# A change to a kernel

A Trainium2 kernel in raw Bass. Each change is traced through the code before it is run; then its result is given, and at the end why.

## The inputs

From the reference program:

~~~python
D_MODEL = 1024
BATCH = 1
SEQ = 256
DEPTH = 1
GRID_W = 64
CTX_LEN = 256
RET_HEADS = 8
RET_QK_DIM = 128
RET_V_DIM = 256
RET_QK = RET_HEADS * RET_QK_DIM
RET_V = RET_HEADS * RET_V_DIM
RET_CHUNK = 128
ROPE_BASE = 10000.0
CONV_DIM = D_MODEL
CONV_WIDTH = 31
N_BRANCHES = 2
N_GROUPS = 4
EXPERTS_PER_GROUP = 8
N_EXPERTS = N_GROUPS * EXPERTS_PER_GROUP
EXPERT_TOP_K = 2
EXPERT_FF = 512
LN_EPS = 1e-5
ALPHA = (2.0 * DEPTH) ** 0.25
BETA = (8.0 * DEPTH) ** -0.25
Q_OFF = 0
K_OFF = Q_OFF + RET_QK
V_OFF = K_OFF + RET_QK
G_OFF = V_OFF + RET_V
GLU_OFF = G_OFF + RET_V
GATE_OFF = GLU_OFF + 2 * CONV_DIM
IN_COLS = GATE_OFF + N_BRANCHES * D_MODEL
DEPTH_2 = 2
N_MIXERS = 2
RMS_EPS = 1e-6
GMLP_EXPAND = 2
GMLP_WIDTH = GMLP_EXPAND * D_MODEL
GMLP_CHUNK = 128
GMLP_GROUPS = 8
GMLP_GROUP_WIDTH = GMLP_WIDTH // GMLP_GROUPS
HEAD_DIM = 64
HEADS_PER_GROUP = D_MODEL // HEAD_DIM
DILATED_GROUPS = ((128, 1), (512, 4), (2048, 16))
N_DIL_GROUPS = len(DILATED_GROUPS)
def setup_inputs(seed=0):
    out = dict(first_inputs(seed))
    for name, value in second_inputs(seed + 1).items():
        if name != "x":
            out[name + "_2"] = value
    return out
def setup_inputs(seed=0):
    import zlib
    import numpy as np
    out = dict(_drawn_inputs(seed))
    spreads = {}
    factors = {'b_ada': 5.249,
     'b_in': 8.0,
     'conv_dw_b': 8.0,
     'conv_ln_g': 26.051,
     'conv_ln_b': 49.476,
     'b_conv_out': 32.61,
     'b_mix_out': 21.913,
     'b_router_grp': 22.998,
     'b_router_exp': 28.041,
     'a_ln_b_2': 5.443,
     'ret_decay_fwd': 3.601,
     'ret_decay_bwd': 3.572,
     'ln1_b': 2.957,
     'ln2_b': 3.235}
    for name, (base, spread) in spreads.items():
        noise = np.random.default_rng([zlib.crc32(name.encode()), seed]).standard_normal(out[name].shape)
        drawn = base * np.exp(spread * noise) if base else spread * noise
        out[name] = __import__('jax').numpy.asarray(drawn.astype(out[name].dtype))
    for name, factor in factors.items():
        out[name] = (out[name] * factor).astype(out[name].dtype)
    return out
~~~

## The kernel

This version passes the check below. Parts that the changes do not touch are left out, as marked.

~~~python
from contextlib import ExitStack
import numpy as np
import concourse.bass as bass
from concourse import mybir
F32 = mybir.dt.float32
F32R = mybir.dt.float32r
BF16 = mybir.dt.bfloat16
ALU = mybir.AluOpType
ACT = mybir.ActivationFunctionType
AX_X = mybir.AxisListType.X
P = 128
T = 256
NT = T // P
D = 1024
KC = D // P
W = 512
HALF_K = 512
UC = HALF_K // P
H = 8
DK = 128
DV = 256
TAPS = 31
PAD = TAPS // 2
NG, NEG = 4, 8
NE = NG * NEG
FF = 512
SLOTS = 64
ROUNDS = T // SLOTS
HEADS = 16
HD = 64
DIL = 3
# ... lines 32 to 35 left out
ARENA = 53200 - RING * UC * W
FLAG_AT = 16512
RING_AT = FLAG_AT + 32
ARENA_AT = RING_AT + 4 * RING * UC * W
# ... lines 40 to 42 left out
GATE, UP, DOWN = 0, 1, 2
CLASSES = 3
PER_ROUND = 6 * NE
RING2 = 4
HI1 = RING - RING2
AUXN = 4
BIAS_ROWS = {"in": 0, "tail": 20, "conv": 28, "mix": 30}
# ... lines 50 to 59 left out
ADA_COPIES = [0, 2, 1, 3]
IN_COLS = {"glu": GLU, "k": KCOLS, "v": VCOLS, "q": QCOLS, "g": GCOLS, "gate": GATECOLS}
# ... lines 62 to 68 stand in the diff
BIDX = [0, 0, 1, 1, 0, 1] * 3 + [0, 1]
def attention_slots():
    steps = {t: [] for t in range(20)}
    for g, first in ((0, 3), (1, 9)):
        for c in range(4):
            for stage, name in ((2, "values"), (1, "turn"), (0, "scores")):
                steps[first + c + stage].append((name, g, c))
# ... lines 76 to 84 left out
def build(nc, a, out):
    with ExitStack() as ctx:
        sems = {}
        def S(name):
            if name not in sems:
                sems[name] = ctx.enter_context(nc.semaphore(name))
            return sems[name]
        arena = nc.alloc_sbuf_tensor_at("arena", [P, ARENA], F32, offset=ARENA_AT)
        at = [0]
        def carve(*shape, on=None):
            n = int(np.prod(shape))
            o = at[0] if on is None else on
            if on is None:
                at[0] += n
                assert at[0] <= ARENA, at[0]
            v = arena[:, o:o + n]
            if len(shape) == 2:
                v = v.rearrange("p (a b) -> p a b", a=shape[0])
            if len(shape) == 3:
                v = v.rearrange("p (a b c) -> p a b c", a=shape[0], b=shape[1])
            if len(shape) == 4:
                v = v.rearrange("p (a b c d) -> p a b c d", a=shape[0], b=shape[1], c=shape[2])
            return v, o
        def single_pass(name, *shape, on=None):
            return nc.alloc_sbuf_tensor_at(name, [P] + list(shape), F32R, offset=RING_AT if on is None else ARENA_AT + 4 * on)
        ring = nc.alloc_sbuf_tensor_at("ring", [P, RING, UC, W], F32, offset=RING_AT)
# ... lines 111 to 114 left out
        _, o_ml = carve(2048)
        z_pad, o_zp = carve(KC, T + 2 * PAD)
        tmp, o_tmp = carve(6, W)
        qT, o_qT = carve(H, T)
        kT, o_kT = carve(H, T)
# ... lines 120 to 122 left out
        v_ctx, o_vc = carve(NT, H * DV)
        consts, o_cn = carve(3 * NT * T + 2 * T + 2 * NT * P + 4 * NT * HD + DIL * 2 * P + P)
        small, o_sm = carve(836)
        conv, _ = carve(KC, T, on=o_ml)
        cz, _ = carve(NT, D, on=o_zp)
        z_tok, _ = carve(2, NT, W, on=o_S + 2048)
        roped, _ = carve(2, NT, W, on=o_XT2)
        o_lo, _ = carve(NT, 4 * DV, on=o_kc)
        o_hi, _ = carve(NT, 4 * DV, on=o_XT2)
        sg, _ = carve(NT, H * DV, on=o_vc)
        gates, _ = carve(NT, 2048, on=o_v)
        mod_tail, _ = carve(2048, on=o_ml)
        gate_f, _ = carve(D, on=o_kT + D)
        uT, _ = carve(16, T, on=o_v)
        x_ctx, _ = carve(NT, D, on=o_vc)
        x_first, _ = carve(NT, D, on=o_zp)
        ada_place = {(0, 0): ring[:, RING2 - 1]}
        for key, on in (((2, 0), o_vc), ((0, 1), o_vc + 2048), ((2, 1), o_kc), ((1, 0), o_S), ((1, 1), o_S + 2048), ((3, 0), o_XT2), ((3, 1), o_ml)):
            ada_place[key] = carve(UC, W, on=on)[0]
        rows16 = arena[0:32, o_tmp:o_tmp + P]
        bias_raw, _ = carve(W, on=o_tmp + 2048)
        bias_cols, _ = carve(36, on=o_tmp + 512)
        b_cols, _ = carve(2 * KC, on=o_tmp + 560)
        rows32 = arena[0:32, o_tmp + 1024:o_tmp + 2048]
        o = o_cn
# ... lines 148 to 165 left out
        la, _ = carve(3, 2 * H, on=o_qT + 2 * W)
# ... lines 167 to 193 left out
        first = {}
        at_unit = {}
        def stream_unit(name, w, c, t, j):
            at_unit[name, t, j] = len(units)
            units.append(w[HALF_K * j:HALF_K * (j + 1), W * c:W * (c + 1)])
        def stream(name, w, cols, nk):
            first[name] = len(units)
# ... lines 201 to 208 left out
        for name, t, j in OUT_ORDER:
            w = {"ret": "w_ret_out", "tail": "w_ada", "conv": "w_conv_out", "mix": "w_mix_out"}[name]
            stream_unit(name, a[w][0], 4 + t if name == "tail" else t, t, j)
        n_before = len(units)
        first["moe"] = n_before
# ... lines 214 to 218 left out
        first["b_out"] = len(units)
        for j in range(2):
            for t in range(2):
# ... lines 222 to 228 stand in the diff
        n_whole = len(whole)
        def part_of(n):
            if n < n_before:
                m = split.index(n)
                return m, w_hi2[m % HI1]
            i = n - first["a"]
            return n - n_moe - n_whole, w_hi_ahead[i] if i < AHEAD else w_hi2[(i - AHEAD) % HI]
        by_vector = split + [first["a"] + 2, first["a"] + 3, first["b"] + 2, first["b_out"]]
        by_pool = [n for n in range(first["a"], len(units)) if n not in by_vector]
        def remainder_ready(eng, n):
            if n in by_vector:
                eng.wait_ge(S("w_lo_vector"), by_vector.index(n) + 1)
            else:
                eng.wait_ge(S("w_lo_full"), by_pool.index(n) + 1)
        def end_of(name, t, nk=2):
            return at_unit[name, t, nk - 1] + 1
# ... lines 245 to 247 left out
        def bring(key, vec, unit):
            row_of[key] = len(rows)
            rows.append(vec)
            row_after.setdefault(unit, []).append(len(rows) - 1)
# ... lines 252 to 290 left out
        for c in range(2):
            bring(("conv_g", c), vec("conv_ln_g", c), at_unit["gate", 2, 1])
            bring(("conv_b", c), vec("conv_ln_b", c), at_unit["gate", 2, 1])
# ... lines 294 to 297 left out
        for t in range(2):
            take_main(("mix", t))
        for key in (("retT", 2), ("retT", 3), ("tail", 0), ("tail", 1), ("tail", 2), ("tail", 3), ("cvT", 0), ("cvT", 1), ("tail", 4), ("mT", 0),
                    ("tail", 5), ("mT", 1), ("tail", 6), ("tail", 7)):
            take_side(key)
        for c in range(2):
            bring(("ln1_g", c), vec("ln1_g", c), at_unit["conv", 1, 1])
        for tt in range(NT):
# ... lines 306 to 335 left out
        for tt in range(NT):
            take(("bT", tt), 2 + tt)
        slots = attention_slots()
        for t in range(20):
# ... lines 340 to 342 left out
            for act, g, c in slots[t]:
# ... lines 344 to 352 left out
        for c in range(2):
            bring(("post1", c), vec("norm_post_2", c, 1), first["b_out"] + 3)
        leads = [("retT", c) for c in range(4)] + [(name, c) for name, n in (("cvT", 2), ("mT", 2), ("aT", 2), ("yT", 4), ("bT", 2), ("oT", 2)) for c in range(n)]
# ... lines 356 to 363 left out
        def pair_evacuated(eng, key):
            p, k = plan[key]
            eng.wait_ge(S("pair_free%d" % p), k)
        def freed(ins, key):
            ins.then_inc(S("pair_free%d" % plan[key][0]), 1)
        def buf(key):
            return pair(plan[key][0])
        def heads_T(t, tt):
            return slice(4 * t, 4 * t + 4), slice(P * tt, P * (tt + 1))
        free0 = o_XT2 + 2048
        b_qT, _ = carve(2, KC, T, on=o_XT)
        b_kT, _ = carve(2, KC, T, on=free0)
        b_v, _ = carve(NT, D, on=free0 + 4096)
        b_acc, _ = carve(DIL, NT, HEADS, HD, on=free0 + 6144)
        b_z, _ = carve(NT, D, on=free0 + 12288)
        b_p, _ = carve(4, 384, on=free0 + 14336)
        b_pT, _ = carve(2, 4, 384, on=free0 + 15872)
        b_t2, _ = carve(NT, W, on=free0 + 18944)
        b_rope, _ = carve(2, NT, W, on=free0 + 19968)
        b_nm, _ = carve(DIL, NT, HEADS, on=o_sm)
        b_s, _ = carve(DIL, NT, HEADS, on=o_sm + 96)
        b_e, _ = carve(DIL, NT, HEADS, on=o_sm + 192)
        b_q, _ = carve(NT, HEADS, on=o_sm + 288)
        a_v, _ = carve(NT, 2048, on=free0)
        a_u, _ = carve(NT, 2048, on=free0 + 4096)
        a_z, _ = carve(NT, 2048, on=free0 + 8192)
        a_ws, _ = carve(KC, P, on=free0 + 12288)
        a_wsT, _ = carve(KC, P, on=free0 + 13312)
        a_tri, _ = carve(P, on=free0 + 14336)
        a_bs, _ = carve(KC, on=free0 + 14336 + P)
        a_bsr = arena[0:KC, free0 + 14600:free0 + 14600 + P]
        y2, _ = carve(NT, D, on=free0 + 6144)
# ... lines 396 to 399 left out
        ot_hi = single_pass("ot_hi", KC, T, on=o_XT)
        ot_lo = single_pass("ot_lo", KC, T, on=o_XT + KC * T)
        w_hi2 = [single_pass("w_hi2_%d" % i, UC, W, on=(RING2 + i - RING) * UC * W) for i in range(2)]
        w_hi2.append(single_pass("w_hi2_2", UC, W, on=free0 + 24064))
        w_hi_ahead = [single_pass("w_hi_ahead%d" % i, UC, W, on=on) for i, on in enumerate((o_v, o_v + 2048))]
        ln2_g, _ = carve(D, on=free0 + 6144)
        ln2_b, _ = carve(D, on=free0 + 7168)
        pre0, _ = carve(D, on=o_bias - 512)
        x_pre1, _ = carve(NT, D, on=free0 + 15600)
        gain1, _ = carve(2, W, on=free0 + 17648)
        h1, _ = carve(NT, D, on=free0 + 19696)
        squares, _ = carve(4, NT)
        row_scale, _ = carve(2, NT)
        w_lo2 = single_pass("w_lo2", RING2, UC, W)
        ut_lo = [single_pass("ut_lo_lat", KC, T, on=o_x), single_pass("ut_lo_ctx", KC, T, on=o_cn)]
        bias_parts = single_pass("bias_parts", W, on=o_bias)
        bias_lead = single_pass("bias_lead", W, on=o_tmp + 2560)
        hot = single_pass("hot", 32, on=o_la)
        rt_lo = single_pass("rt_lo", 16, T, on=o_qT)
# ... lines 419 to 425 stand in the diff
        selw, _ = carve(NT, 2, SLOTS, on=free0 + 5120)
        selT = single_pass("selT", T, on=free0 + 5376)
        slot_weight, _ = carve(2, on=free0 + 5696)
        weighted, _ = carve(T, on=free0 + 5700)
        hT, _ = carve(FF // P, SLOTS, on=free0 + 8704)
        gate_act, _ = carve(FF // P, SLOTS, on=o_cn + 2048)
        gate_up_out, _ = carve(FF, on=free0 + 8192)
        ye_hi = single_pass("ye_hi", W, on=free0 + 9216)
        ye_lo = single_pass("ye_lo", W, on=free0 + 9728)
        ye, _ = carve(W, on=free0 + 9216)
        place_at = {(0, GATE): o_S, (0, UP): o_kc, (1, GATE): o_vc + 2048, (1, UP): o_XT + 2048, (1, DOWN): o_aux, (2, DOWN): o_v}
        places = {key: carve(KC, W, on=on)[0] for key, on in place_at.items()}
        for key, slot in (((0, DOWN), 4), ((2, GATE), 0), ((2, UP), 2)):
            places[key] = ring[:, slot:slot + 2].rearrange("p s k c -> p (s k) c")
        assert o_S == free0 + 11504 and o_v == o_S + 4096 and o_kc == o_v + 4096 and o_vc == o_kc + 2048 and o_vc + 4096 == o_cn
        assert o_XT == o_aux + 2048 and o_XT2 == o_XT + 4096
        logits_T, _ = carve(NT, P, on=free0 + 3072)
        h_parts = [nc.alloc_sbuf_tensor_at("h_part%d" % i, [P, NT, D], BF16, offset=ARENA_AT + 4 * (free0 + 1024 * i)) for i in range(3)]
        h_rest, _ = carve(NT, D, on=o_XT + 2048)
        h_moe, _ = carve(NT, D, on=o_qT)
        gain_h, _ = carve(D, on=o_cn)
        bias_h, _ = carve(D, on=o_kT)
        bias_rows, _ = carve(D, on=o_kT + D)
# ... lines 449 to 451 left out
        spare, _ = carve(2)
        iota, _ = carve(T, on=free0 + 4352)
        before, _ = carve(P, on=free0 + 4608)
        slot_of, _ = carve(NT, NE, on=free0 + 4928)
        most, _ = carve(2, on=free0 + 4992)
        flag_f = arena[0:1, free0 + 5000:free0 + 5001]
        comb, _ = carve(NT, NE, on=free0 + 4608)
        rt, o_rt = carve(1024, on=free0 + 6300)
        h_tok, _ = carve(NT, D, on=free0 + 8192)
# ... lines 461 to 464 left out
        def done_base(rd):
            return PER_ROUND * (rd - 1) if rd else n_before
        def expert_full(m, part):
            return S("expert_full%d" % (CLASSES * m + part))
# ... lines 469 to 473 left out
        def _(sp):
            names = ["c_rows", "c_rope1", "c_dist_f", "c_dist_b", "c_log", "c_mask"]
            views = [row_fb, rope1, dist_f, dist_b, log_c, amask]
            def unit(n, src):
                if n >= RING2:
                    sp.wait_ge(S("unit_done"), n - RING2 + 1)
                k = slots_of[n]
                sp.dma_start(ring[:, k], src.rearrange("(k p) c -> p k c", p=P)).then_inc(S("w_full%d" % k), 16)
# ... lines 482 to 486 left out
            def expert_load(e, m, part):
                w = a["w_exp_" + PARTS[part]]
                src = w[0, bass.ds(e, 1), :, :].rearrange("e (p k) c -> p (e k c)", k=4 if part == DOWN else 8)
                sp.dma_start(places[m, part].rearrange("p k c -> p (k c)"), src).then_inc(expert_full(m, part), 16)
            def ada_unit(t, j):
                src = a["w_ada"][0][HALF_K * j:HALF_K * (j + 1), W * t:W * (t + 1)]
                sp.dma_start(ada_place[t, j], src.rearrange("(k p) c -> p k c", p=P)).then_inc(S(ADA_SIGNAL[t, j][0]), 16)
# ... lines 494 to 499 stand in the diff
            sp.dma_start(rows16[16:32], a["b_ada"][0:1, 0:2 * D].rearrange("o (k p) -> (o k) p", p=P)).then_inc(S("load_rows"), 16)
# ... lines 501 to 504 left out
            sp.dma_start(pick[0], a["c_pick"]).then_inc(S("load_pick"), 16)
# ... lines 506 to 509 left out
            for part in range(2):
                for name, b in (("in", a["b_in"]), ("tail", a["b_ada"][0:1, 2 * D:6 * D]), ("conv", a["b_conv_out"]), ("mix", a["b_mix_out"])):
                    r = 32 * part + BIAS_ROWS[name]
# ... lines 513 to 519 stand in the diff
                rows_for(n)
                if n == at_unit["glu", 1, 0]:
# ... lines 522 to 527 left out
                if n == at_unit["glu", 0, 1]:
                    sp.wait_ge(S("ada_done"), ADA_ORDER.index((2, 0)) + 1)
                    sp.dma_start(x_ctx, a["ctx"][0].rearrange("(t p) c -> p t c", p=P)).then_inc(S("load_ctx"), 16)
                if n == end_of("v", 3) + RING2:
                    sp.wait_ge(S("unit_done"), end_of("v", 3))
                    for name, v in (("c_dist_f", dist_f), ("c_dist_b", dist_b), ("c_log", log_c)):
                        sp.dma_start(v, a[name]).then_inc(S("load_distances"), 16)
                if n == at_unit["gate", 2, 1]:
                    sp.wait_ge(S("ret_exps"), H)
                    sp.dma_start(pick[1], a["c_pick"]).then_inc(S("load_pick"), 16)
                    sp.wait_ge(S("ret_summed"), H)
                    expert_load(0, 0, GATE)
                if n == end_of("gate", 3) + RING2:
                    sp.wait_ge(S("unit_done"), end_of("gate", 3))
                    sp.dma_start(x, a["x"][0].rearrange("(t p) c -> p t c", p=P)).then_inc(S("load_x"), 16)
# ... lines 543 to 554 stand in the diff
                    for name, v in (("c_rows", row_fb), ("c_rope1", rope1)):
                        sp.dma_start(v, a[name]).then_inc(S("load_rope"), 16)
                    sp.dma_start(wr[:, :, 0:NG], a["w_router_grp"][0].rearrange("(p k) g -> p k g", p=P)).then_inc(S("load_router"), 16)
                    sp.dma_start(wr[:, :, NG:36], a["w_router_exp"][0].rearrange("(p k) g -> p k g", p=P)).then_inc(S("load_router"), 16)
# ... lines 559 to 571 stand in the diff
                expert_load(1, 1, UP)
                sp.wait_ge(S("row_used"), row_of["a_ln_g", 0])
                expert_load(1, 1, DOWN)
                for v, name in ((ln2_g, "ln2_g"), (ln2_b, "ln2_b"), (pre0, "norm_pre_2")):
                    sp.dma_start(v, a[name][0:1].broadcast_to([P, D])).then_inc(S("load_gains"), 16)
            def next_expert(e, j, rd):
                done = (done_base(rd) if rd else n_before) - 6 * CLASSES
                for part in (GATE, UP, DOWN):
                    sp.wait_ge(S("unit_done" + suffix(rd)), e * 6 + (done + 6 * j + (6 if part == DOWN else 4)))
                    expert_load(e + j, class_of(j, rd), part)
            def stream_round(rd):
                if rd == 0:
                    first_experts()
                else:
                    if rd == 1:
                        sp.wait_ge(S("unit_done"), n_before + n_moe)
                    else:
                        sp.wait_ge(S("unit_done_b"), done_base(rd))
                    for e in range(CLASSES):
                        for part in (GATE, UP, DOWN):
                            expert_load(e, class_of(e, rd), part)
# ... lines 593 to 597 left out
            def units_ahead(again):
                for i in range(RING2):
                    n = first["a"] + i
                    k = slots_of[n]
                    if not again:
                        sp.wait_ge(S("unit_done"), n_before + 6 * (NE - 3) + 4)
# ... lines 604 to 608 left out
            with sp.If(more > 0):
                for i in range(RING2):
                    n = first["a"] + i
                    sp.wait_ge(S("w_full%d" % slots_of[n]), 16 * fills[n])
                sp.wait_ge(S("w_hi_full"), part_of(first["a"] + AHEAD - 1)[0] + 1)
# ... lines 614 to 617 left out
            for n in range(first["a"] + RING2, len(units)):
                if n == first["a"] + RING2:
# ... lines 620 to 632 left out
        def _(pe):
            def claim(key):
                p, k = plan[key]
                if k > 1:
                    pe.wait_ge(S("pair_free%d" % p), k - 1)
                return pair(p)
# ... lines 639 to 641 left out
            def gemm_unit(name, t, j, hi, lo, nk=2, bias=None, at=0, half=None, between=None):
                n = at_unit[name, t, j]
                o = claim((name, t)) if j == 0 else buf((name, t))
# ... lines 645 to 647 left out
                pe.wait_ge(S("w_hi_full"), m + 1)
                for tt in range(NT):
                    for c in range(UC):
                        x_ = slice(P * tt, P * (tt + 1))
# ... lines 652 to 657 left out
                for tt in range(NT):
                    for c in range(UC):
                        x_ = slice(P * tt, P * (tt + 1))
# ... lines 661 to 664 left out
                mm.then_inc(S("unit_done"), 1)
# ... lines 666 to 676 left out
            def token_lead(name, j, tt, turned):
                n = at_unit[name, 0, j]
                o = claim((name, 0)) if j == 0 and tt == 0 else buf((name, 0))
                x_ = slice(P * tt, P * (tt + 1))
# ... lines 681 to 683 left out
                pe.wait_ge(S("w_hi_full"), m + 1)
# ... lines 685 to 690 left out
            def token_rest(name, j, tt):
# ... lines 692 to 696 left out
                if tt == NT - 1:
                    mm.then_inc(S("unit_done"), 1)
# ... lines 699 to 714 left out
            def turn(key, src, sem, value=1):
# ... lines 716 to 726 left out
            def row_products(o, j, s_, w):
                for c in range(UC):
                    quarter = slice(32 * c, 32 * (c + 1))
                    mm = pe.matmul(o[quarter, 0, :], s_[:, UC * j + c].rearrange("p a b -> p (a b)"), w[:, c, :], start=(j == 0), stop=(j == 1))
                return mm
# ... lines 732 to 739 left out
            def spread_tail(t):
# ... lines 741 to 743 left out
                pe.matmul(o[:, 1, :], pick[1][:, 0, :], mod_rows[1][:, t % 2, :], start=False, stop=True).then_inc(S("mod_spread"), 1)
            def ada_rows(t, j):
# ... lines 746 to 749 left out
                row_products(o, j, s_cols[0], ada_place[t, j]).then_inc(S("ada_done"), 1)
# ... lines 751 to 791 left out
            def both_unit(name, t, j):
                n = at_unit[name, t, j]
                m, w = part_of(n)
                for s in range(2):
# ... lines 796 to 801 left out
                    if s == 0:
                        pe.wait_ge(S("w_hi_full"), m + 1)
                    for tt in range(NT):
                        x_ = slice(P * tt, P * (tt + 1))
# ... lines 806 to 811 left out
                    for tt in range(NT):
                        x_ = slice(P * tt, P * (tt + 1))
# ... lines 814 to 816 left out
                    if s == 1:
                        mm.then_inc(S("unit_done"), 1)
# ... lines 819 to 850 left out
            def ret_scores(i):
# ... lines 852 to 854 left out
                o = claim(("sc", i))
# ... lines 856 to 860 left out
            def ret_values(i):
                o = claim(("av", i))
# ... lines 863 to 904 left out
                    pair_evacuated(pe, ("cvT", j))
                gemm_unit("conv", t, j, xt2_hi, cv_lo, bias=BIAS_ROWS["conv"] + t, between=between)
# ... lines 907 to 912 stand in the diff
                pe.wait_ge(S("w_full%d" % slots_of[n]), 16 * fills[n])
                row_products(o, j, s_cols[1], ring[:, slots_of[n]]).then_inc(S("unit_done"), 1)
# ... lines 915 to 917 left out
            def turn_merged(c):
                pe.wait_ge(S("merged"), c + 1)
                turn(("mT", c), lambda tt, j: cz[:, tt, W * c + P * j:W * c + P * (j + 1)], "mT_turned")
# ... lines 921 to 923 left out
            tail_unit(0, 0)
            ret_unit(0, 1)
            tail_unit(0, 1)
            ret_unit(0, 2)
            spread_tail(0)
            tail_unit(1, 0)
            ret_unit(0, 3)
            tail_unit(1, 1)
            ret_unit(1, 0)
            spread_tail(1)
            tail_unit(2, 0)
            ret_unit(1, 1)
            tail_unit(2, 1)
            ret_unit(1, 2)
            spread_tail(2)
            tail_unit(3, 0)
            tail_unit(3, 1)
# ... lines 941 to 943 left out
            tail_unit(4, 0)
            conv_unit(0, 1)
            tail_unit(4, 1)
# ... lines 947 to 950 left out
            tail_unit(5, 0)
            tail_unit(5, 1)
# ... lines 953 to 964 stand in the diff
                for k in range(KC):
                    mm = pe.transpose(o[:, k // 4, P * (k % 4):P * (k % 4 + 1)], h_moe[:, tt, P * k:P * (k + 1)], ident)
                mm.then_inc(S("eT_turned"), 1)
            def route(tt):
                pair_evacuated(pe, ("eT", tt))
                o = claim("router") if tt == 0 else buf("router")
# ... lines 971 to 973 left out
            def turn_logits():
                pe.wait_ge(S("logits_left"), NT)
                o = buf("router")
                for tt in range(NT):
                    mm = pe.transpose(o[:, tt, 2 * P:2 * P + 36], logits_T[0:36, tt, :], ident[0:36, 0:36])
                mm.then_inc(S("logits_turned"), 1)
# ... lines 980 to 990 stand in the diff
            pe.matmul(o[:, 0, 0:NE], before_b[:, :], hits_b[:, 0, :], start=True, stop=True)
            pe.matmul(o[:, 1, 0:NE], ones_b[:, :], hits_b[:, 0, :], start=True, stop=False)
            pe.matmul(o[:, 1, 0:NE], before_b[:, :], hits_b[:, 1, :], start=False, stop=True).then_inc(S("ranked"), 1)
            stay_busy(claim("most"), 10)
            y = [buf("moe_y0"), buf("moe_y1")]
            def most_filled():
                pe.wait_ge(S("most_ready"), 1)
                claim("most")
                pe.transpose(ps[0:1, 2 * plan["most"][0], 0:P], most[:, 0:1], ident).then_inc(S("most_turned"), 1)
                for tt in range(NT):
                    claim("moe_y%d" % tt)
            def gate_up_product(e, odd, rd, m, loads):
# ... lines 1003 to 1005 left out
                for part in (GATE, UP):
                    pe.wait_ge(expert_full(m, part), loads)
                for k in range(KC):
                    for i in range(2):
                        for q in range(2):
                            x_ = x_pair[:, k, SLOTS * odd + 32 * q:SLOTS * odd + 32 * (q + 1)]
                            mm = pe.matmul(ps[SLOTS * i + 32 * q:SLOTS * i + 32 * (q + 1), 0, :], x_, places[m, GATE + i][:, k, :],
                                           start=(k == 0), stop=(k == KC - 1))
                mm.then_inc(S("unit_done" + suffix(rd)), 4)
            def down_product(rd, m, loads):
# ... lines 1016 to 1021 left out
                mm.then_inc(S("unit_done" + suffix(rd)), 2)
            def gather(e, half, rd):
                pe.wait_ge(S("sel_ready"), e + NE * rd + 2)
                for k in range(UC * half, UC * (half + 1)):
                    o_ = P * (k % UC)
                    for i, part in enumerate(h_parts):
                        for tt in range(NT):
                            mm = pe.matmul(ps[:, 0 if half else 2, o_:o_ + P], part[:, tt, P * k:P * (k + 1)], sel[:, tt, :],
                                           start=(i == 0 and tt == 0), stop=(i == 2 and tt == NT - 1))
                mm.then_inc(S("gathered"), 1)
            def scatter(begin):
                for tt in range(NT):
                    for part in (ye_hi, ye_lo):
                        for j in range(2):
                            s_ = slice(SLOTS * j, SLOTS * (j + 1))
                            mm = pe.matmul(y[tt][:, j, :], selT[s_, P * tt:P * (tt + 1)], part[s_, :],
                                           start=(begin and part is ye_hi), stop=False, skip_group_check=True)
                mm.then_inc(S("scattered"), 1)
            def scatter_whole(rd):
                pe.wait_ge(S("ye_whole"), rd + 1)
                for tt in range(NT):
                    for j in range(2):
                        s_ = slice(SLOTS * j, SLOTS * (j + 1))
# ... lines 1045 to 1047 left out
            def expert(e, odd, rd, m, loads, head=False, begin=False, tail=False):
# ... lines 1049 to 1062 left out
                if not tail:
# ... lines 1064 to 1194 left out
        def _(dve):
# ... lines 1196 to 1254 left out
            def rest_part(name, c, hi, lo, key=None, f=None):
                dve.wait_ge(S("part_lead"), lead_no(name, c))
                def part(v, f):
                    return v[:, f:f + 4, :].rearrange("p k (t n) -> p t k n", t=NT)
                key = key or (name, c)
                src = buf(key).rearrange("p t (k n) -> p t k n", k=4)
                freed(dve.tensor_tensor(part(lo, 4 * c if f is None else f), src, part(hi, 4 * c).bitcast(F32), ALU.subtract), key)
            def own_remainder(n):
                m, w = part_of(n)
                dve.wait_ge(S("w_hi_full"), m + 1)
                dve.tensor_tensor(w_lo2[:, slots_of[n]], ring[:, slots_of[n]], w[:, :, :].bitcast(F32), ALU.subtract).then_inc(S("w_lo_vector"), 1)
# ... lines 1266 to 1324 left out
            def gated(i):
                pair_evacuated(dve, ("glu", 2 * i + 1))
                dve.wait_ge(S("unit_done"), end_of("glu", 2 * i))
# ... lines 1328 to 1436 left out
            def rope_q(t):
# ... lines 1438 to 1442 left out
                dve.wait_ge(S("unit_done"), end_of("q", t))
# ... lines 1444 to 1571 left out
            def gate_ret(t):
                dve.wait_ge(S("sig_gates"), 4)
                dve.wait_ge(S("unit_done"), end_of("ret", t, 4))
                v = gates[:, :, W * t:W * (t + 1)]
                freed(dve.tensor_tensor(v, v, buf(("ret", t)), ALU.mult), ("ret", t))
            def merge(t):
                dve.wait_ge(S("cvT_turned"), 2)
                dve.wait_ge(S("unit_done"), end_of("conv", t))
# ... lines 1580 to 1596 left out
            rest_part("mT", 0, ot_hi, ot_lo)
            merge(1)
            lo_of("mix", 0, 0)
            rest_part("mT", 1, ot_hi, ot_lo)
            lo_of("mix", 1, 0)
            lo_of("mix", 0, 1)
# ... lines 1603 to 1611 left out
            for t in range(2, 6):
                pair_evacuated(dve, ("tail", t))
# ... lines 1614 to 1622 left out
            lo_of("mix", 1, 1)
            def add_mixed(t, tt):
                cols = slice(W * t, W * (t + 1))
                v = h_moe[:, tt, cols]
                pair_evacuated(dve, ("tail", t))
                ins = dve.tensor_tensor(v, buf(("mix", t))[:, tt, :], gt[:, cols], ALU.mult)
                if tt == 1:
                    freed(ins, ("mix", t))
                    pair_evacuated(dve, ("mix", t))
                else:
                    link(ins)
                    settle()
                link(dve.scalar_tensor_tensor(x[:, tt, cols], x[:, tt, cols], ALPHA, v, ALU.mult, ALU.add))
                settle()
                link(dve.bn_stats(stats[:, tt, t, :], x[:, tt, cols]))
# ... lines 1638 to 1650 left out
                dve.tensor_tensor(h_rest[:, tt, :], h_moe[:, tt, :], h_parts[0][:, tt, :], ALU.subtract).then_inc(S("h_left"), 1)
            def h_second_rest(tt):
# ... lines 1653 to 1666 stand in the diff
            dve.wait_ge(S("load_slots"), 32)
            link(dve.tensor_copy(before_b[:, :], before))
# ... lines 1669 to 1686 left out
            pick, l8, m1, hit1, hit2, m2, e2, wsum, w1, w2 = rb(NT, NG, NEG), rb(NT, NEG), rb(NT), rb(NT, NEG), rb(NT, NEG), rb(NT), rb(NT), rb(NT), rb(NT), rb(NT)
# ... lines 1688 to 1693 left out
            def first_max(hit, src, mx, n):
                one(dve.tensor_reduce(mx, src, AX_X, ALU.max))
                one(dve.tensor_tensor(hit, src, wide(mx, n), ALU.is_equal))
# ... lines 1697 to 1703 left out
            for tt in range(NT):
                link(dve.tensor_tensor(pick[:, tt], el[:, tt], g_hit[:, tt].unsqueeze(2).broadcast_to([P, NG, NEG]), ALU.mult))
            settle()
            for tt in range(NT):
                link(dve.tensor_reduce(l8[:, tt], pick[:, tt].rearrange("p g e -> p e g"), AX_X, ALU.add))
# ... lines 1709 to 1770 left out
            def second_half(e, rd):
                dve.wait_ge(S("gathered"), e + NE * rd + 2)
                dve.tensor_copy(x_pair[:, UC:KC, :].rearrange("p k s -> p (k s)"), ps[:, 0, :]).then_inc(S("x_half1"), 2)
# ... lines 1774 to 1842 left out
            def rest_tokens(name, tt):
                dve.wait_ge(S("part_lead"), lead_no(name, tt))
                x_ = slice(P * tt, P * (tt + 1))
# ... lines 1846 to 1994 left out
            for t in range(20):
                if BKIND[t] in "qk":
                    tab = 0 if BKIND[t] == "q" else 1
                    dve.wait_ge(S("unit_done"), end_of("b", t))
# ... lines 1999 to 2069 left out
        def _(pool):
# ... lines 2071 to 2079 left out
            def remainders_to(end):
                for n in by_pool:
# ... lines 2082 to 2084 left out
                    pool.wait_ge(S("w_hi_full"), m + 1)
# ... lines 2086 to 2130 left out
        def _(act):
            def evacuate(key, dst, view=None, func=ACT.Copy):
                src = buf(key) if view is None else view(buf(key))
# ... lines 2134 to 2139 left out
            def leading_to(done):
                while led[0] < min(done + HI, len(units)):
                    n = led[0]
                    if n >= first["a"] + AHEAD + HI:
                        act.wait_ge(S("unit_done"), n - HI + 1)
# ... lines 2145 to 2148 left out
            def leading_part(n):
                act.wait_ge(S("w_full%d" % slots_of[n]), 16 * fills[n])
                act.activation(part_of(n)[1][:, :, :], ring[:, slots_of[n]], ACT.Copy).then_inc(S("w_hi_full"), 1)
# ... lines 2152 to 2154 left out
            def lead(name, t, j):
                n = at_unit[name, t, j]
                m, _ = part_of(n)
                if m >= HI1:
                    act.wait_ge(S("unit_done"), split[m - HI1] + 1)
                leading_part(n)
            def product_rows(name, t, i):
                act.wait_ge(S("unit_done"), end_of(name, t))
                if i >= 6:
                    act.wait_ge(S("mod_spread"), i - 5)
# ... lines 2165 to 2194 left out
            def sigmoid_z(i):
                act.wait_ge(S("unit_done"), end_of("glu", 2 * i + 1))
# ... lines 2197 to 2203 left out
            def context_k(t):
                act.wait_ge(S("unit_done"), end_of("k", t))
                evacuate("k_ctx%d" % t, k_ctx[:, :, W * t:W * (t + 1)])
            def both_v(t):
                act.wait_ge(S("lat_done"), t + 3)
                evacuate("v_lat%d" % t, v_lat[:, :, W * t:W * (t + 1)])
                act.wait_ge(S("unit_done"), end_of("v", t))
# ... lines 2211 to 2293 left out
            def silu_g(i):
                act.wait_ge(S("unit_done"), end_of("g", i))
# ... lines 2296 to 2298 left out
            def sigmoid_gate(t):
                act.wait_ge(S("ret_summed"), H)
                act.wait_ge(S("unit_done"), end_of("gate", t))
# ... lines 2302 to 2344 left out
            def spread(t):
                act.wait_ge(S("mod_spread"), t + 1)
                evacuate(("tail", t), (mod_tail, gain_h, gate_f)[max(0, t // 2 - 1)][:, W * (t if t < 4 else t % 2):][:, 0:W], lambda p_: p_[:, 1, :])
            lead("ret", 0, 1)
            lead("ret", 0, 2)
            product_rows("tail", 0, 4)
# ... lines 2351 to 2353 left out
            product_rows("tail", 1, 5)
# ... lines 2355 to 2359 left out
            product_rows("tail", 2, 6)
            spread(2)
            lead("ret", 1, 3)
            product_rows("tail", 3, 7)
# ... lines 2364 to 2369 left out
            product_rows("tail", 4, 8)
            lead("conv", 1, 1)
            spread(4)
            lead_part("mT", 0, ot_hi)
            lead("mix", 0, 0)
            product_rows("tail", 5, 9)
            lead("mix", 1, 0)
# ... lines 2377 to 2385 stand in the diff
                act.activation(h_parts[0][:, tt, :], h_moe[:, tt, :], ACT.Copy).then_inc(S("h_part"), 1)
            def evacuate_h(tt):
                act.wait_ge(S("eT_turned"), tt + 1)
                evacuate(("eT", tt), XT2[:, :, P * tt:P * (tt + 1)].rearrange("p (c k) n -> p c k n", c=2), lambda p_: p_.rearrange("p c (k n) -> p c k n", k=4))
# ... lines 2390 to 2399 stand in the diff
                act.wait_ge(S("h_left"), tt + 1)
                act.activation(h_parts[1][:, tt, :], h_rest[:, tt, :], ACT.Copy).then_inc(S("h_part"), 1)
# ... lines 2402 to 2412 left out
            def first_half(e, rd):
                act.wait_ge(S("gathered"), e + NE * rd + 1)
                act.activation(x_pair[:, 0:UC, :].rearrange("p k s -> p (k s)"), ps[:, 2, :], ACT.Copy).then_inc(S("x_half0"), 2)
# ... lines 2416 to 2419 left out
            def output_whole(rd):
                act.wait_ge(S("unit_done" + suffix(rd)), 6 * NE + done_base(rd))
                act.activation(ye, ps[:, 3, :], ACT.Copy, scale=slot_weight[:, 0:1]).then_inc(S("ye_whole"), 1)
            def hi_ahead(i, again):
                n = first["a"] + i
                k = slots_of[n]
# ... lines 2426 to 2429 left out
                act.activation(part_of(n)[1][:, :, :], ring[:, k], ACT.Copy).then_inc(S("hi_restored" if again else "w_hi_full"), 1)
            def expert(e, odd, rd, head=False):
                gi = e + (odd + NE * rd)
                done = e * 6 + (6 * odd + done_base(rd))
                if not head:
                    act.wait_ge(S("unit_done" + suffix(rd)), done)
                    act.activation(ye_hi[:, :], ps[:, 3, :], ACT.Copy, scale=slot_weight[:, 0:1]).then_inc(S("ye_hi"), 1)
                act.wait_ge(S("unit_done" + suffix(rd)), done + 4)
# ... lines 2438 to 2460 left out
            with act.If(more > 0):
# ... lines 2462 to 2465 left out
                for i in range(AHEAD, RING2):
                    act.wait_ge(S("w_full%d_b" % slots_of[first["a"] + i]), 16)
# ... lines 2468 to 2471 left out
            def square(junk, src, i, tt):
                act.activation(junk, src, ACT.Square, scale=D ** -0.5, accum_out=squares[:, i, tt:tt + 1]).then_inc(S("squared"), 1)
# ... lines 2474 to 2477 left out
            def first_product(key, nk):
                act.wait_ge(S("unit_done"), end_of(key[0], key[1], nk))
# ... lines 2480 to 2483 left out
            def last_product(key, nk, half):
                act.wait_ge(S("squared"), 6 * half - 2)
                for tt in range(NT):
                    if tt == 0:
                        act.wait_ge(S("y_half"), half)
                    else:
                        act.wait_ge(S("unit_done"), end_of(key[0], key[1], nk))
# ... lines 2491 to 2499 left out
            for t in range(12):
                leading_to(end_of("a", t) - 1)
                act.wait_ge(S("unit_done"), end_of("a", t))
# ... lines 2503 to 2518 left out
            for t in range(20):
                g = BGROUP[t]
                leading_to(end_of("b", t) - 1)
                if BKIND[t] in "vz":
                    act.wait_ge(S("unit_done"), end_of("b", t))
# ... lines 2524 to 2567 left out
    for part in range(2):
# ... lines 2569 to 2626 left out
~~~

## The check

Each version is built for the chip and then run in the instruction-level simulator with its race detector on. The run must end, and the outputs must be finite and agree with the reference within bounds. A version can fail by a data race, a semaphore race, a deadlock, NaN or inf, wrong values, a read of memory that it has not written, or a refusal by the build. The simulator fills memory that was never written with NaN and refuses most reads of bytes that still belong to an earlier tile. The race detector takes semaphore waits and drains, with what follows from them, as order. Queue order serves between TensorE's matmuls and transposes, except in the row-tile case below; on another engine it does not order a compute instruction's write after an earlier compute instruction's read, whatever the distance. It also counts as data races, when nothing orders them, two engines on one PSUM bank and 32-partition quadrant, reads included; two matmuls from different row tiles of one tiling mode into one bank and quadrant; and two Pool instructions in which different Q7 cores both read or both write the same 16 partitions, the cores being counted from each operand's start partition. A wait on an engine's compute instruction covers its earlier compute instructions. Most reads of SBUF or PSUM bytes last written under another tensor's name are refused, padding included.

## Change 1, to the kernel above

~~~diff
--- before.py
+++ after.py
@@ -62,7 +62,7 @@
 OUT_ORDER = [("ret", 0, 0), ("tail", 0, 0), ("ret", 0, 1), ("tail", 0, 1), ("ret", 0, 2), ("tail", 1, 0), ("ret", 0, 3), ("tail", 1, 1),
              ("ret", 1, 0), ("tail", 2, 0), ("ret", 1, 1), ("tail", 2, 1), ("ret", 1, 2), ("tail", 3, 0), ("tail", 3, 1), ("ret", 1, 3),
              ("conv", 0, 0), ("tail", 4, 0), ("conv", 0, 1), ("tail", 4, 1), ("conv", 1, 0), ("conv", 1, 1), ("tail", 5, 0), ("tail", 5, 1),
-             ("mix", 0, 0), ("mix", 1, 0), ("mix", 0, 1), ("mix", 1, 1), ("tail", 6, 0), ("tail", 6, 1), ("tail", 7, 0), ("tail", 7, 1)]
+             ("mix", 0, 0), ("mix", 1, 0), ("tail", 6, 0), ("tail", 6, 1), ("mix", 0, 1), ("mix", 1, 1), ("tail", 7, 0), ("tail", 7, 1)]
 BCOLS = [6 * g + c for g in range(3) for c in (0, 2, 1, 3, 4, 5)] + [18, 19]
 BKIND = ["q", "k", "q", "k", "v", "v"] * 3 + ["z", "z"]
 BGROUP = [0] * 6 + [1] * 6 + [2] * 8
@@ -222,7 +222,7 @@
                 stream_unit("b_out", a["b_w_out_2"][0], t, t, j)
         slots_of, fills = [], []
         for n in range(len(units)):
-            slots_of.append(n % RING2 if n < n_before else None if n < first["a"] else (n - first["a"]) % RING2)
+            slots_of.append(n % RING2 if n < at_unit["tail", 7, 0] else None if n < first["a"] else (n - first["a"]) % RING2)
             fills.append(slots_of.count(slots_of[n]))
         whole = [at_unit[key] for key in at_unit if key[0] == "tail"]
         split = [n for n in range(n_before) if n not in whole]
@@ -419,7 +419,8 @@
         cv_lo = single_pass("cv_lo", KC, T, on=o_tmp)
         o_log = o_cn + 2 * NT * T
         s_cols = [carve(KC, 2, 16, on=o_kT)[0], carve(KC, 2, 16, on=o_log)[0]]
-        pick = [carve(2, P, on=o_kT + 1024)[0], carve(2, P, on=o_log + 256)[0]]
+        pick = [carve(2, P, on=o_kT + 1024)[0], carve(2, P, on=o_cn + 2048)[0]]
+        last_place = [carve(UC, W, on=on)[0] for on in (o_vc + 2048, o_zp)]
         mod_rows = [carve(2, W, on=o_qT)[0], carve(2, W, on=o_tmp + 2048)[0]]
         x_pair, _ = carve(KC, P, on=free0 + 3072)
         sel = nc.alloc_sbuf_tensor_at("sel", [P, NT, P], BF16, offset=ARENA_AT + 4 * (free0 + 4096))
@@ -494,6 +495,9 @@
             def first_x(c):
                 cols = slice(W * c, W * (c + 1))
                 sp.dma_start(x_first[:, :, cols], a["x"][0][:, cols].rearrange("(t p) c -> p t c", p=P)).then_inc(S(("load_x", "load_x1")[c]), 16)
+            def last_unit(j):
+                src = a["w_ada"][0][HALF_K * j:HALF_K * (j + 1), W * 11:W * 12]
+                sp.dma_start(last_place[j], src.rearrange("(k p) c -> p k c", p=P)).then_inc(S("load_tail"), 16)
             ada_unit(0, 0)
             sp.dma_start(rows16[0:8], a["c"].rearrange("o (k p) -> (o k) p", p=P)).then_inc(S("load_rows"), 16)
             sp.dma_start(rows16[8:16], a["c_ctx"].rearrange("(k p) -> k p", p=P)).then_inc(S("load_rows"), 16)
@@ -513,7 +517,7 @@
                     rows_ = b.rearrange("o (r c) -> (o r) c", c=W)
                     sp.dma_start(bias_raw[r:r + rows_.shape[0]], rows_).then_inc(S("load_bias"), 16)
             ada_unit(2, 1)
-            for n in range(n_before):
+            for n in range(at_unit["tail", 7, 0]):
                 if n == at_unit["glu", 0, 1]:
                     sp.wait_ge(S("ada_done"), ADA_ORDER.index((0, 0)) + 1)
                 unit(n, units[n])
@@ -543,12 +547,14 @@
                 if n == at_unit["tail", 4, 1]:
                     sp.wait_ge(S("retT_turned"), 4)
                     expert_load(0, 0, UP)
-                if n == at_unit["tail", 6, 0]:
+                if n == at_unit["tail", 6, 1]:
                     sp.wait_ge(S("merged"), 2)
                     expert_load(2, 2, DOWN)
-                if n == n_before - 1:
+                    last_unit(0)
+                if n == at_unit["mix", 1, 1]:
                     sp.wait_ge(S("unit_done"), end_of("conv", 1))
                     sp.wait_ge(S("mT_turned"), 2)
+                    last_unit(1)
                     sp.dma_start(iota, a["c_iota"]).then_inc(S("load_slots"), 16)
                     sp.dma_start(before, a["c_before"]).then_inc(S("load_slots"), 16)
                 if n == at_unit["glu", 2, 1]:
@@ -559,13 +565,13 @@
                     sp.dma_start(br[:, 0:NG], a["b_router_grp"].broadcast_to([P, NG])).then_inc(S("load_router"), 16)
                     sp.dma_start(br[:, NG:36], a["b_router_exp"].broadcast_to([P, NE])).then_inc(S("load_router"), 16)
             def first_experts():
+                sp.wait_ge(S("unit_done"), end_of("tail", 6))
+                expert_load(2, 2, UP)
                 sp.wait_ge(S("unit_done"), end_of("mix", 1))
                 expert_load(0, 0, DOWN)
-                for part, slots in ((GATE, (0, 1)), (UP, (2, 3))):
-                    sp.wait_ge(S("unit_done"), max(n for n in range(n_before) if slots_of[n] in slots) + 1)
-                    expert_load(2, 2, part)
+                expert_load(2, 2, GATE)
                 sp.wait_ge(S("h_ready"), NT)
-                sp.wait_ge(S("mod_spread"), 8)
+                sp.wait_ge(S("unit_done"), n_before)
                 expert_load(1, 1, GATE)
                 sp.wait_ge(S("h_left"), 4)
                 sp.wait_ge(S("routed"), NT)
@@ -907,6 +913,27 @@
             def mix_unit(t, j, between=None):
                 pair_evacuated(pe, ("mT", j))
                 gemm_unit("mix", t, j, ot_hi, ot_lo, bias=BIAS_ROWS["mix"] + t, between=between)
+            def mix_by_tile():
+                for tt in range(NT):
+                    x_ = slice(P * tt, P * (tt + 1))
+                    for t in range(2):
+                        n = at_unit["mix", t, 1]
+                        o = buf(("mix", t))
+                        m, w = part_of(n)
+                        if tt == 0:
+                            pe.wait_ge(S("w_hi_full"), m + 1)
+                        for c in range(UC):
+                            pe.matmul(o[:, tt, :], ot_hi[:, UC + c, x_], w[:, c, :], start=False, stop=False)
+                            pe.matmul(o[:, tt, :], ot_lo[:, UC + c, x_], w[:, c, :], start=False, stop=False)
+                        if tt == 0:
+                            remainder_ready(pe, n)
+                        for c in range(UC):
+                            mm = pe.matmul(o[:, tt, :], ot_hi[:, UC + c, x_], w_lo2[:, slots_of[n], c, :], start=False, stop=(c == UC - 1))
+                        mm.then_inc(S("mix_tile" if tt == 0 else "unit_done"), 1)
+            def last_tail(j):
+                o = claim(("tail", 7)) if j == 0 else buf(("tail", 7))
+                pe.wait_ge(S("load_tail"), 32)
+                row_products(o, j, s_cols[1], last_place[j]).then_inc(S("unit_done"), 1)
             def tail_unit(t, j):
                 n = at_unit["tail", t, j]
                 o = claim(("tail", t)) if j == 0 else buf(("tail", t))
@@ -953,12 +980,12 @@
             mix_unit(0, 0, between=lambda: turn_merged(1))
             spread_tail(5)
             mix_unit(1, 0)
-            mix_unit(0, 1)
-            mix_unit(1, 1)
             tail_unit(6, 0)
             tail_unit(6, 1)
-            tail_unit(7, 0)
+            pair_evacuated(pe, ("mT", 1))
+            mix_by_tile()
             spread_tail(6)
+            last_tail(0)
             def turn_h(tt):
                 pe.wait_ge(S("h_ready"), tt + 1)
                 o = claim(("eT", tt))
@@ -980,11 +1007,11 @@
             pe.wait_ge(S("load_router"), 64)
             turn_h(0)
             route(0)
-            tail_unit(7, 1)
+            last_tail(1)
             turn_h(1)
             route(1)
+            turn_logits()
             spread_tail(7)
-            turn_logits()
             o = claim(("rank", 0))
             stay_busy(o, 32)
             pe.wait_ge(S("hits_ready"), 1)
@@ -1653,14 +1680,14 @@
                 dve.wait_ge(S("h_part"), NT + tt + 1)
                 dve.tensor_tensor(h_parts[2][:, tt, :], h_rest[:, tt, :], h_parts[1][:, tt, :], ALU.subtract).then_inc(S("h_left"), 1)
             dve.wait_ge(S("load_x"), 32)
-            dve.wait_ge(S("unit_done"), end_of("mix", 0))
-            for tt in range(NT):
-                add_mixed(0, tt)
-            dve.wait_ge(S("unit_done"), end_of("mix", 1))
-            add_mixed(1, 0)
+            for t in range(2):
+                dve.wait_ge(S("mix_tile"), t + 1)
+                add_mixed(t, 0)
             ln1_asked(0)
             expert_input(0)
-            add_mixed(1, 1)
+            for t in range(2):
+                dve.wait_ge(S("unit_done"), end_of("mix", t))
+                add_mixed(t, 1)
             ln1_asked(1)
             expert_input(1)
             h_first_rest(0)
@@ -2377,9 +2404,9 @@
             lead_part("mT", 1, ot_hi)
             spread(5)
             lead("mix", 0, 1)
-            lead("mix", 1, 1)
             act.wait_ge(S("merged"), 2)
             product_rows("tail", 6, 10)
+            lead("mix", 1, 1)
             spread(6)
             def h_lead(tt):
                 act.wait_ge(S("h_ready"), tt + 1)
@@ -2390,10 +2417,12 @@
             def logits_left(tt):
                 act.wait_ge(S("routed"), tt + 1)
                 act.activation(logits_T[0:36, tt, :], buf("router")[0:36, tt, 0:P], ACT.Copy).then_inc(S("logits_left"), 1)
-            h_lead(0)
             evacuate_h(0)
             logits_left(0)
             product_rows("tail", 7, 11)
+            for t in range(2):
+                pair_evacuated(act, ("mix", t))
+            h_lead(0)
             h_lead(1)
             evacuate_h(1)
             for tt in range(NT):
~~~

### Trace

1. Hunks in order.
- OUT_ORDER: the two `tail 6` units move before `("mix",0,1)`; the last six become tail60, tail61, mix01, mix11, tail70, tail71.
- `slots_of`: tail 7 units get `None`.
- `pick[1]` moves from `o_log + 256` to `o_cn + 2048`; `last_place` is added at `o_vc + 2048` and `o_zp`.
- SP: `last_unit` on `load_tail`; the unit loop stops at `at_unit["tail",7,0]`; the triggers move; `first_experts` is reordered.
- PE: `mix_by_tile` with semaphore `mix_tile`, `last_tail`, a new order, `turn_logits` before `spread_tail(7)`.
- DVE: `add_mixed` goes by token tile. ACT: lead(mix,1,1) and `h_lead(0)` move, and `pair_evacuated` is added.

2. Numbering. Let N = n_before. Then mix00 = N-8, mix10 = N-7, tail60 = N-6, tail61 = N-5, mix01 = N-4, mix11 = N-3, tail70 = N-2, tail71 = N-1. The PE issue order is mix00, mix10, tail60, tail61, mix_by_tile (mix01 then mix11 increments `unit_done`), last_tail(0), last_tail(1). It agrees with unit numbers, so `end_of` keeps its meaning: end_of(mix,0) = N-3, end_of(mix,1) = N-2, end_of(tail,7) = N.

3. Ring slots. Is n_before a multiple of 4? The units of `a` use `(n - first["a"]) % RING2` and start anew, and `fills` counts per slot, so removing two fills lowers later fills by one consistently. The number of tail units is 16, ret 8, conv 4, mix 4: 32. The earlier units are (glu, k, v, q, g, gate) times 2, that is 2·(4+2+4+2+4+4)=40 if `GATE_OFF` gives four gate tiles of 512. N = 72 is then a multiple of 4. Slots: tail60 (66) = 2, tail61 (67) = 3, mix01 (68) = 0, mix11 (69) = 1.

4. `places[2, UP]` is ring slots 2 and 3; `places[2, GATE]` is slots 0 and 1. `expert_load(2, 2, UP)` waits `unit_done >= end_of("tail", 6)` = 68, after which slots 2 and 3 are read out. `row_products` reads slots 2 and 3 by PE alone, so nothing else reads them. GATE waits end_of(mix,1) = 70. Slots 0 and 1 are also read by ACT's lead and by the remainder, both of which PE waited for before `unit_done`. That closes it, given the slot arithmetic.

5. `expert_load(0,0,DOWN)` goes to `ring[:, 4:6]`, the region of `w_hi2_0` and `w_hi2_1` at `(RING2 + i - RING) * UC * W`. Who reads w_hi2 last? mix units, done at 70. The wait is 70. Fine. Tail units are in `whole`, so `part_of` never touches them.

6. SP deadlock? Loop trips run to n = 69. At n=67 (tail 6,1): `unit` waits `unit_done >= 64`, then `merged >= 2`. Merging needs conv 1 (end_of conv 1 = 60 in this numbering), whose units are loaded already. Is tail51 = 63, mix00 = 64, mix10 = 65? Yes. Then `expert_load(2,2,DOWN)` at o_v (gates, dead after merged) and `last_unit(0)` at `o_vc + 2048`, 2048 floats.

7. Who holds o_vc + 2048? `sg` is `carve(NT, H*DV, on=o_vc)`, 4096 floats, and `x_ctx`. `sg` is used in the retention branch, its output turned as retT before `ret` products; `expert_load(0,0,UP)` at o_kc waits `retT_turned`. `places[1, GATE]` is also at `o_vc + 2048`, for 4096 floats, to o_vc + 6144 = o_cn + 2048. So last_place[0] is overwritten by `expert_load(1,1,GATE)`, which now waits `unit_done >= n_before`, after last_tail(1). The GATE place ends exactly at o_cn + 2048, where the new `pick[1]` begins, so the two do not meet. sg is dead at `merged >= 2`: merge follows gate_ret, which follows ret products, which follow retT.

8. `pick[1]` at o_cn + 2048, 2·128 = 256 floats. The load is at n == at_unit["gate",2,1], after `ret_exps >= H`, and was at o_log + 256 = o_cn + 512 + 256·... with T = 256, NT = 2: o_log = o_cn + 1024, so the old place was o_cn + 1280 to 1536. What sits at o_cn + 2048 to 2304? consts begins with 3·NT·T = 1536 floats (dist_f, dist_b, log_c by `o_log = o_cn + 2*NT*T`); its size sum also has 2T = 512, 2·NT·P = 512 and 4·NT·HD = 512.

9. Which view is the block at 2048? The carving lines 148 to 165 are left out. `c_names` are rows, rope1, dist_f, dist_b, log, mask, and the shapes fit row_fb (2T) then rope1 or another 512. `row_fb` and `rope1` are loaded at `n == at_unit["glu", 2, 1]`, which is before the gate units. rope1 serves q and k in retention; rope_q runs at q, before gate 2. The pick load waits `ret_exps >= H` and scores come after rope, so rope1 is dead if it is this block. `gate_act` is also at `o_cn + 2048`, 4·64 = 256 floats: exactly `pick[1]`.

10. Question: can `gate_act` be written before spread_tail(7) reads `pick[1]`? gate_act is written in the expert phase, after an `unit_done` from gate_up_product, which PE issues after spread_tail(7). That wait covers PE's earlier instructions. Closed. `ut_lo_ctx` at o_cn (2048 floats, to o_cn+2048) ends before pick as well. `gain_h` at o_cn, 1024 floats, is spread at t = 4, 5: o_cn to 1024. It does not meet `s_cols[1]` at o_cn + 1024 to 1280.

11. Is `s_cols[1]` overwritten before last_tail(1)? `places[1, GATE]` covers o_cn to o_cn + 2048, so it covers s_cols[1]. Its load waits `unit_done >= 72`, posted by last_tail(1). It also covers gain_h, used in making h; `h_ready >= NT` precedes it. The former wait for `mod_spread >= 8` protected the old pick at o_cn + 1280; the new pick is outside. Closed.

12. last_place[1] at o_zp, 2048 floats: `cz` is `carve(NT, D, on=o_zp)`, the merged rows, read by turn_merged. last_unit(1) is issued at n = 69 after `mT_turned >= 2`, with `end_of("conv",1)`. conv's z_pad is dead by then. iota and before stay in place. Who writes o_zp next? tmp begins at o_zp + 8·286 = 2288, so it is disjoint. Expert places: o_aux, o_S, o_kc, o_v, o_vc + 2048, o_XT + 2048; none is at o_zp by a printed line. `h_parts` live at free0, free0 + 1024·i, 3072 floats; `x_pair` at free0 + 3072.

13. Where is free0 against o_zp? free0 = o_XT2 + 2048 and the assert says o_S = free0 + 11504. XT and XT2 precede free0, after the aux; carve order has o_ml, z_pad, tmp, qT, kT, then the hidden ones up to o_S. free0 to o_S, 11504 floats, must contain z_pad only if XT2 comes before it. Lines 111 to 114 are left out and may carve XT and XT2 first. Then free0 + 2048 = o_XT2 + 4096 is perhaps o_ml: z_pad starts at free0 + 4096, tmp at free0 + 6384, qT at 9456, kT at 11504. But o_S would then be 13552, against 11504: so the sum is 2048 off.

14. Correcting: o_ml = o_XT2 + 2048 = free0 fits if XT2 holds 2048 floats: o_zp = free0 + 2048, tmp = free0 + 4336, qT = free0 + 7408, kT = free0 + 9456, S = free0 + 11504. It matches the assert exactly. So o_zp covers free0 + 2048 to free0 + 4096.

15. What lives there: `h_parts[2]` at free0 + 2048 to 3072 (BF16, NT·D = 2048 elements, 1024 words); `x_pair` and `logits_T` at free0 + 3072, the latter 256 floats. last_place[1] holds w_ada rows for last_tail(1), with UC·W = 2048 floats. So `logits_left(0)` writes free0 + 3072 to 3200 on partitions 0 to 35, inside last_place[1] chunk 2 (floats 1024 to 1152).

16. Order of these: PE issues turn_h(0), route(0), last_tail(1), turn_h(1), route(1). ACT runs `evacuate_h(0)`, then `logits_left(0)`, waiting only `routed >= 1`. route(0) posts `routed` before last_tail(1) reads last_place[1]. So the ACT write to free0 + 3072.. and PE's read of `last_place[1][:, 2, 0:128]` have no semaphore between them, unless a hidden line adds one. In route, `routed` increments stand in lines 971 to 973, left out, but `logits_left(tt)` waits `tt + 1` and turn_logits waits `logits_left >= NT` only.

17. Does anything shift the ACT write after last_tail(1)? product_rows(tail,7) waits end_of(tail,7) but stands after logits_left(0). `logits_left(0)` itself only has `routed >= 1`. Nothing closes it. In last_tail(1) the moving operand is `w[:, 2, :]` over partitions 0 to 127 and columns 0 to 511, so partitions 0 to 35 and columns 0 to 127 overlap. A race on every schedule, and the values read may be logits.

18. h_parts[2] is written by h_second_rest on DVE after `h_part >= 3`; ACT reaches that after product_rows(tail,7), so it is ordered. `iota` at free0 + 4352 and `before` at free0 + 4608 lie past 4096. h_parts[0] at free0 is `mod_tail` space (o_ml): mod_tail is read through both add_mixed, hence ACT's new `pair_evacuated(act, ("mix", t))` before h_lead(0).

19. PSUM: mix_by_tile writes tt=1 banks while DVE reads tt=0 banks; `pair` has two banks, so they differ. mix_tile increments come t = 0, then 1; `add_mixed(t,0)` waits t + 1. `freed` is on tt == 1 only. Sound. The remainder for mix11: lead(mix,1,1) after product_rows(tail,6) needs unit_done 68, which PE gives before mix_by_tile. DVE's `lo_of("mix",1,1)` precedes add_mixed. No cycle.

20. Weighing. The build and waits look sound. The place that stays open is last_place[1] at o_zp = free0 + 2048, overlapped by logits_T at free0 + 3072, written by ACT after `routed >= 1` while last_tail(1) comes behind route(0) on PE. The reconstruction of o_zp fits the printed assert exactly. A data race is the forecast; wrong gate values would be the lesser alternative.

Verdict before the run: it fails with a data race (chance of passing: 13 in 100).

### Result

The version failed with a data race.

~~~text
RaceCondition: Single-core race (core 0)
WRITE(arena_49) without proper synchronization with prior op READ(arena_49) which is PE instruction #2138, but this WRITE is only synchronized with PE instructions through #2135.
Prior Instruction I-3260 :  PE Matmult out=[dt.float32@ps_set+265216:[[4096, 32], [1, 512]]] in=[dt.float32@arena_49_set+13312:[[40912, 128], [1, 512]], dt.float32@arena_49_set+37296:[[40912, 128], [1, 32]]] start_tensor_calc=False stop_tensor_calc=True tile_size=(128, 32) tile_position=(0, 64) 
Current Instruction I-15250 : ACT Activation wait:S[routed]>=1 out=[dt.float32@arena_49_set+13312:[[40912, 36], [1, 128]]] in=[dt.float32@ps_set+2048:[[4096, 36], [1, 128]], 0, 1, 0] func=ActivationFunctionType.Copy  update:S[logits_left]++1
~~~

## Trying a fix

Step 16 holds: the WRITE is `logits_left(0)`, waiting only `routed`>=1; PE #2138 is chunk 2 of `last_tail(1)`, at 13312. Likewise, moved `turn_logits` lets DVE fill `rt` (free0 + 6300 to 7324) beside `spread_tail(7)` reading `mod_rows[1]` row 1 (from free0 + 6896), if it reaches there.

~~~diff
--- before.py
+++ after.py
@@ -1011,6 +1011,6 @@
             turn_h(1)
             route(1)
+            spread_tail(7)
             turn_logits()
-            spread_tail(7)
             o = claim(("rank", 0))
             stay_busy(o, 32)
@@ -2419,6 +2419,6 @@
                 act.activation(logits_T[0:36, tt, :], buf("router")[0:36, tt, 0:P], ACT.Copy).then_inc(S("logits_left"), 1)
             evacuate_h(0)
+            product_rows("tail", 7, 11)
             logits_left(0)
-            product_rows("tail", 7, 11)
             for t in range(2):
                 pair_evacuated(act, ("mix", t))
~~~

`product_rows("tail", 7, 11)` waits for `unit_done` at `end_of("tail", 7)`, posted after the last read of `last_place[1]`, so the logits copy follows it. PE needs `logits_left` only in `turn_logits`, behind `last_tail(1)`, so no cycle arises. `logits_turned` again covers `spread_tail(7)`. The remaining risk is another overlap of `last_place` or the new `pick[1]` with a view carved in left-out lines, which the first race could hide. Chance of passing: 70 in 100.

The patched version passed the check.

The run confirms that the patch cures the reported race; it was not run on a chip. The edit on ACT (the second hunk) supplies the missing order and gives up the early logits copy. The edit on PE (the first hunk) undoes the change's move of `turn_logits`, and no run shows that it was needed. How far `rt` is filled, and that DVE waits for `logits_turned`, were guesses at left-out lines. No other printed place calls for mending.

## Why change 1 failed

The rule that decides the case comes from the check: an order between two engines must follow from semaphore waits or drains, and a wait on an engine's compute instruction covers it and its earlier compute instructions, not later ones. `last_tail(1)` comes after the one that `routed` covers. Before the change, `tail_unit(7, 1)` read a ring slot, away from `logits_T`.

A chip is exposed too (not run). The Trainium skill's page "Trainium Architecture — The Big Picture" calls unsynchronised concurrent access a real hazard, and PE could multiply logits in place of `w_ada` values.

The trace in hindsight. The forecast was right. Step 16 decided it, resting on the o_zp place of step 14 and the overlap of step 15. The message confirms all three, and settles the doubt about unseen lines inside route.

Step 6 is false in "end_of conv 1 = 60". Conv (1, 1) is unit 61, so the value is 62; its no-deadlock finding stands, since tail (5, 1) is 63.

Step 7 is false in naming `x_ctx` at `o_vc + 2048`: it has NT·D = 2048 floats from `o_vc` and ends there. The step's finding on `sg` does not depend on it.

Step 8 is false in "o_cn + 512 + 256·...": o_log + 256 is o_cn + 1280, as the same step then says. Step 13's layout, `z_pad` at free0 + 4096, was withdrawn by step 14.

Step 9 guessed at left-out carving lines. The patched version keeps `pick[1]` at its new place and passed, so the check finds no conflict for it there. Steps 7, 12 and 18 also rest partly on left-out lines.

To carry over. When a late weight load is moved from a ring slot into arena space freed by another buffer, list every view carved over that range and check that each later writer is ordered after the last matmul that reads the bytes it writes; a wait that covers only earlier instructions of that engine is not enough.
